# Bidirectional state-space scan and gated convolution block with output projection

A Trainium2 kernel in Tile, and a series of changes to it. Each change is traced through the code, then its result is given.

The kernel takes 18 tiles of 128 tokens (2 context, 16 latent) through input projections, a forward state scan, convolutions, a backward state pass and a gated output projection. The projections split their matrix operands into a high and a low F32R part, and three matmuls per `k` accumulate into PSUM. The last stage visits the tiles in `order` (17 down to 2, then 1 and 0): the first tile is written out by hand before the loop, and the loop adds `k` = 0 to 15 of the current tile into `pso[i]` while the next two tiles are prepared and the previous one is finished. The generators in `last` write the final three row blocks of `GS[1]` while the first tiles are being prepared. Tile's tracked dependencies and the slots of each tag order the engines, and `InOrder` pins the vector, scalar and tensor streams to program order in the last stage.

## The inputs

The reference program's inputs, by name, type and shape:

~~~text
x_prompt: float32 [1, 256, 1024]
x_sample: float32 [1, 2048, 1024]
state_ssd: float32 [1, 1, 2, 16, 64, 128]
c: float32 [1, 1024]
c_ctx: float32 [1024]
w_mod: float32 [1, 1024, 3072]
b_mod: float32 [1, 3072]
g_pre: float32 [1, 1024]
g_post: float32 [1, 1024]
w_in: float32 [1, 1024, 5664]
ssd_conv_w: float32 [1, 5, 1536]
ssd_conv_b: float32 [1, 1536]
ssd_a_log: float32 [1, 2, 16]
ssd_dt_bias: float32 [1, 2, 16]
ssd_d: float32 [1, 16]
ssd_norm_g: float32 [1, 1024]
conf_conv_w: float32 [1, 31, 1024]
conf_conv_b: float32 [1, 1024]
conf_ln_g: float32 [1, 1024]
conf_ln_b: float32 [1, 1024]
w_out: float32 [1, 2048, 1024]
~~~

## The kernel

This version passes the check below. Parts that the changes do not touch are left out, as marked.

~~~python
from contextlib import ExitStack
import concourse.bass as bass
import concourse.tile as tile
from concourse import mybir
from concourse.masks import make_identity
from concourse._compat import with_exitstack
F32 = mybir.dt.float32
F32R = mybir.dt.float32r
BF16 = mybir.dt.bfloat16
AF = mybir.ActivationFunctionType
ALU = mybir.AluOpType
MUL, ADD, SUB, MAX, MIN = ALU.mult, ALU.add, ALU.subtract, ALU.max, ALU.min
PSUM = bass.MemoryType.PSUM
DRAM = bass.MemoryType.DRAM
P = 128
D = 1024
KT = D // P
NH = 16
HD = 64
NT = 18
NCTX = 2
LAT = 2048
EPS = 1e-6
HT = (10, 8)
TOK = (0, 256, 768, 1280, 1792)
BNS = (256, 512, 512, 512, 512)
ORDER = ((1, 2, 0), (3, 4))
SLOT = (0, 1, 2, 2, 1)
RAWO = (2, 260, 772, 130, 642)
NF = 3
PREP = 16
Z0, XBC0, DT0, GA0, GB0, GS0 = 0, 1024, 2560, 2592, 3616, 4640
WCOL = [c + j * 128 for c, n in ((XBC0, 12), (GA0, 8), (GB0, 8), (Z0, 8), (GS0, 8)) for j in range(n)]
NCT = 12
N1 = 1280
N2 = 1152
CW = 31
C_CONVW, C_CONVB, C_GPRE, C_NORMG, C_LNG, C_LNB = 0, 60, 72, 80, 88, 96
C_CONFW, C_CONFB, C_C, C_BSH, C_BSC = 104, 352, 360, 376, 384
NCOL = 392
NEG = -1.0e30
LN_FLOOR = 2.0611536181902037e-09
def merge(a, na, b, nb):
    steps, x, y = [], 0, 0
    for _ in range(na + nb):
        if y * na >= x * nb and x < na or y >= nb:
            steps.append(a)
            x += 1
        else:
            steps.append(b)
            y += 1
    return steps
def take(gen, n):
    for _ in range(n):
        yield next(gen, None)
class InOrder:
    def __init__(self, tc, eng):
        self._tc, self._eng, self.on = tc, eng, False
    def here(self, name, *a, **k):
        return self._tc.keep_in_program_order(getattr(self._eng, name)(*a, **k))
    def __getattr__(self, name):
        f = getattr(self._eng, name)
        if not self.on:
            return f
        return lambda *a, **k: self._tc.keep_in_program_order(f(*a, **k))
@with_exitstack
def backbone_kernel(ctx, tc, xa, xt_in, cols, rows, wconv, conf_b, gp_row, bg_row, state0, w_mod, w_dt, w_in, w_out,
                    y_ctx, y_lat, new_state):
    nc = tc.nc
    G, DMA = nc.gpsimd, nc.sync
    V, S, T = (InOrder(tc, e) for e in (nc.vector, nc.scalar, nc.tensor))
    const = ctx.enter_context(tc.tile_pool(name="const", bufs=1))
    psp = ctx.enter_context(tc.tile_pool(name="psum", bufs=1, space=PSUM))
    drp = ctx.enter_context(tc.tile_pool(name="dram", bufs=1, space=DRAM))
    def bank(tag, name):
        return psp.tile([P, 512], F32, tag=tag, name=name, bufs=3 if tag == "mm" else 5)
    def dram(name, shape):
        return drp.tile(shape, F32, tag=name, name=name)
    XB = [dram(f"xb{h}", [NCT * P, n]) for h, n in ((0, N1), (1, N2))]
    HALO = dram("halo", [NCT, P, 130])
    ZS = [dram(f"zs{h}", [D, HT[h] * P]) for h in range(2)]
    GL = [dram(f"gl{j}", [P, NT * P]) for j in range(KT)]
    GS = [dram(f"gs{h}", [D, HT[h] * P]) for h in range(2)]
    CV = dram("cv", [D, NT * P])
    YP = [dram(f"yp{i}", [P, D]) for i in range(NT)]
    ST = [dram(f"st{i}", [P, D]) for i in range(NT)]
    LT = [dram(f"lt{h}", [HT[h] * 32, P]) for h in range(2)]
    EL = [dram(f"el{h}", [HT[h] * 32, P]) for h in range(2)]
    GGD = dram("ggd", [2, D])
    WHD = [dram(f"whd{t}", [P, D]) for t in range(len(WCOL))]
    WLD = [dram(f"wld{t}", [P, D]) for t in range(len(WCOL))]
    def xb_slice(i, c0, n):
        h = 0 if i < 9 else 1
        off = i * P if i < 2 else (258 + (i - 2) * P if i < 9 else (i - 9) * P)
        return XB[h][c0 * P:(c0 + n) * P, off:off + P].rearrange("(c p) t -> p c t", p=P)
    def place(i):
        return (0, i) if i < HT[0] else (1, i - HT[0])
    def chan_slice(buf, i):
        h, il = place(i)
        return buf[h][:, il * P:(il + 1) * P].rearrange("(c p) t -> p c t", p=P)
    gaps = iter(range(9))
    def gap(pool, n):
        pool.tile([P, n // 4], F32, name=f"gap{next(gaps)}")
    gap(const, 96)
    ident = const.tile([P, P], F32, name="ident")
    make_identity(nc, ident)
    cv = const.tile([P, NCOL], F32, name="cv")
    DMA.dma_start(cv, cols)
    nhalf = const.tile([P, 1], F32, name="nhalf")
    G.memset(nhalf, -0.5)
    ones = const.tile([P, P], F32, name="ones")
    G.memset(ones, 1.0)
    eTb = const.tile([P, NT, NH], F32, name="eTb")
    S1 = const.tile([P, 2, KT], F32, name="S1")
    SH = const.tile([P, 2, KT], F32, name="SH")
    b3 = lambda t: t.rearrange("p (h c) -> p h c", c=HD)
    bh = lambda t: t.unsqueeze(2).to_broadcast([P, 8, HD])
    def rstd_of(pool, ms, name):
        r = pool.tile([P, 1], F32, tag="rstd", name=name, bufs=4)
        G.tensor_tensor(r, ms, nhalf, ALU.pow)
        return r
    def decay_rows(dst, i, d):
        h, il = place(i)
        r0 = il * 32 + d * NH
        for j in range(2):
            src = EL[h][r0:r0 + NH, :].rearrange("(q j) l -> j q l", j=2)[j]
            DMA.dma_start(dst[j * HD:(j + 1) * HD], src.partition_broadcast(HD))
    def state_out(d, Ssrc, out):
        for g in range(2):
            ps = bank("ss", f"so{d}{g}")
            for c in range(4):
                T.transpose(ps[:, c * P:(c + 1) * P], Ssrc[g][:, c * P:(c + 1) * P], ident)
            so = out(f"son{d}{g}")
            S.copy(so, ps)
            DMA.dma_start(new_state[d, g * 8:(g + 1) * 8].rearrange("(c h) p n -> (h p) c n", h=2),
                          so.rearrange("p (c n) -> p c n", n=P))
    def state_in(d, Sdst, st):
        DMA.dma_start(st, state0[d].rearrange("(c h) p n -> (h p) c n", h=2))
        for g in range(2):
            ps = bank("ss", f"si{d}{g}")
            for c in range(4):
                T.transpose(ps[:, c * P:(c + 1) * P], st[:, 4 * g + c, :], ident)
            S.copy(Sdst[g], ps)
    ph_h = ExitStack()
    wp = ph_h.enter_context(tc.tile_pool(name="wp", bufs=1, side="right"))
    evp = ph_h.enter_context(tc.tile_pool(name="evp", bufs=1, side="right"))
    ph_b = [ExitStack() for _ in range(3)]
    hps = [None] * 3
    for b in (2, 1, 0):
        hps[b] = ph_b[b].enter_context(tc.tile_pool(name=f"hp{b}", bufs=1, side="right"))
    ph_a = ExitStack()
    pa = ph_a.enter_context(tc.tile_pool(name="pa", bufs=1))
    ph_c = ExitStack()
    cp = ph_c.enter_context(tc.tile_pool(name="cp", bufs=1, side="right"))
    def ev(name):
        return evp.tile([P, 512], F32, tag="ev", name=name, bufs=3)
    def big(name):
        return cp.tile([P, D], F32, tag="x4", name=name, bufs=3)
    def slab(name):
        return cp.tile([P, 1284], F32, tag="c5", name=name, bufs=5)
    sc = pa.tile([P, 2, 8], F32, name="sc")
    rw = pa.tile([P, 64], F32, name="rw")
    dcol = pa.tile([P, 8], F32, name="dcol")
    nega = pa.tile([P, 32], F32, name="nega")
    cwh = pa.tile([P, 72], F32, name="cwh")
    V.tensor_scalar(cwh, cv[:, 0:72], 0.5, None, MUL)
    cfb2 = pa.tile([P, 8], F32, name="cfb2")
    V.tensor_scalar(cfb2, cv[:, C_CONFB:C_CONFB + 8], 2.0, None, MUL)
    wdr = pa.tile([P, KT, 32], F32, name="wdr")
    eTf = pa.tile([P, NT, NH], F32, name="eTf")
    gap(pa, 32)
    wdt = pa.tile([P, KT * 64 + 64], F32R, name="wdt")
    G.memset(wdt[:, KT * 64:].bitcast(F32), 0.0)
    DT = pa.tile([P, HT[0], 32], F32, name="DT")
    WB = pa.tile([P, NT, 32], F32, name="WB")
    WS = pa.tile([P, NT, 32], F32, name="WS")
    Sf = [pa.tile([P, 512], F32, name=f"Sf{g}") for g in range(2)]
# ... lines 178 to 182 left out
    def load_x(b):
        for i in range(TOK[b] // P, (TOK[b] + BNS[b]) // P):
            xin[i] = cp.tile([P, D], F32, tag="x4", name=f"xin{i}", bufs=3)
            DMA.dma_start(xin[i], xa[i * P:(i + 1) * P, :])
    def modulation(h):
        mp = bank("mm", f"mp{h}")
        for k in range(KT):
            if h == 1 and k in (4, 5):
                wm = None
                if k == 4:
                    wm = pa.tile([P, 2, 512], F32, tag="xT", name=f"wm{h}_{k}", bufs=1)
            elif h == 1 and k > 5:
                wm = cp.tile([P, 2, 512], F32, tag="x4", name=f"wm{h}_{k}", bufs=3)
            else:
                w = 2 if h else 4
                if k % w == 0:
                    wms = hps[0 if h else 2].tile([P, w, 2, 512], F32, tag="ab"[k // w], name=f"wm{h}_{k}")
                wm = wms[:, k % w]
            src = w_mod[k * P:(k + 1) * P, 0:2 * D].rearrange("p (s c) -> p s c", s=2)[:, :, h * 512:(h + 1) * 512]
            if wm is None:
                wm = [pa.tile([P, 512], F32, tag=f"el{e}", name=f"wm{h}_{k}{e}", bufs=1) for e in range(2)]
# ... lines 204 to 226 left out
    def hprep(b, out):
        o, BN = TOK[b], BNS[b]
        nt = BN // P
        hh = hps[SLOT[b]].tile([P, KT, BN], F32R, tag="a", name=f"hh{b}")
        hl = hps[SLOT[b]].tile([P, KT, BN], F32R, tag="b", name=f"hl{b}")
# ... lines 232 to 235 left out
        def load_t(k):
            ts[k] = pa.tile([P, 512], F32, tag=f"lb{k % 2}", name=f"ht{b}_{k}", bufs=4)[:, :BN]
            DMA.dma_start(ts[k], xt_in[k * P:(k + 1) * P, o:o + BN])
# ... lines 239 to 248 left out
        for t in range(nt):
            i = o // P + t
            ms = evp.tile([P, 1], F32, tag="ms", name=f"ms{i}", bufs=4)
# ... lines 252 to 262 left out
        def split(k):
            t = ts.pop(k)
            S.copy(hh[:, k, :], t)
            V.tensor_tensor(hl[:, k, :], t, hh[:, k, :].bitcast(F32), SUB)
# ... lines 267 to 301 left out
    def load_w(half, c0):
        t = WCOL.index(c0)
        wl = wp.tile([P, KT, P], F32R, tag="wl", name=f"wl{c0}_{half}", bufs=3)
        wh = wp.tile([P, KT, P], F32R, tag="wh", name=f"wh{c0}_{half}", bufs=3)
# ... lines 306 to 310 left out
        for u in range(2):
            ks = slice(4 * u, 4 * u + 4)
            wr = wp.tile([P, 4, P], F32, tag="wr", name=f"wr{c0}_{u}", bufs=2)
# ... lines 314 to 327 left out
    def next_w():
        while len(wq) < 3 and wcols:
            wq.append(load_w(*wcols.pop(0)))
        return wq.pop(0)
    def mm_cm(ps, w, h):
        wh, wl = w
        hh, hl = h
        BN = hh.shape[2]
        for k in range(KT):
            T.matmul(ps[:, :BN], wh[:, k, :], hh[:, k, :], start=(k == 0), stop=False)
            T.matmul(ps[:, :BN], wh[:, k, :], hl[:, k, :], start=False, stop=False)
            T.matmul(ps[:, :BN], wl[:, k, :], hh[:, k, :], start=False, stop=(k == KT - 1))
            yield
    def dt_post(half):
        n = HT[half]
        sl = slice(half * HT[0], half * HT[0] + n)
        tb = pa.tile([P, D], F32, tag="xT", name=f"dtb{half}", bufs=1)
        dt = pa.tile([P, 512], F32, tag="yo", name=f"dtv{half}", bufs=1)[:, 0:n * 32].rearrange("p (i h) -> p i h", h=32)
# ... lines 346 to 374 left out
        tri = pa.tile([P, 512], F32, tag="sb", name=f"tri{half}", bufs=1)[:, 0:2 * P].rearrange("p (d l) -> p d l", d=2)
# ... lines 376 to 436 left out
        def tail_step():
            if tails and next(tails[0], 0) == 0:
                tails.pop(0)
                if tails:
                    next(tails[0], 0)
# ... lines 442 to 478 left out
    def gab_unit(half, j, hb):
# ... lines 480 to 492 left out
        if half:
            gl_done.add(j)
    def silu_unit(half, c0, dst, j, hb, order=None):
        w = next_w()
        for b in order or ORDER[half]:
            BN, o = BNS[b], TOK[b] - half * HT[0] * P
            ps = bank("mm", f"sp{half}_{c0}_{j}_{b}")
            yield from mm_cm(ps, w, hb[b])
            th = ev(f"sth{half}_{c0}_{j}_{b}")[:, :BN]
            S.activation(th, ps[:, :BN], AF.Tanh, scale=0.5)
            V.scalar_tensor_tensor(th, th, 1.0, ps[:, :BN], ADD, MUL)
            DMA.dma_start(dst[half][j * P:(j + 1) * P, o:o + BN], th)
    def gate_rows():
        acc = [slab(f"gacc{a}") for a in range(2)]
        for k in range(KT):
            wg = big(f"wg{k}")
            DMA.dma_start(wg, w_mod[k * P:(k + 1) * P, 2 * D:3 * D])
            for a in range(2):
                if k == 0:
                    V.here("tensor_scalar", acc[a][:, :D], wg, sc[:, a, 0:1], None, MUL)
                else:
                    V.here("scalar_tensor_tensor", acc[a][:, :D], wg, sc[:, a, k:k + 1], acc[a][:, :D], MUL, ADD)
            yield
        br = [slab("bgr0")[0:1, :D], slab("bgr1")[0:1, :D]]
        DMA.dma_start(br[0], bg_row)
        DMA.dma_start(br[1], gp_row)
        for a in range(2):
            for n in range(2):
                ps = bank("ss", f"gp{a}{n}")
                cs = slice(n * 512, (n + 1) * 512)
                T.matmul(ps[0:1, :], ones[:, 0:1], acc[a][:, cs], start=True, stop=True)
                o = big(f"gr{a}{n}")[0:1, :512]
                V.tensor_tensor(o, ps[0:1, :], br[0][:, cs], ADD)
# ... lines 526 to 528 left out
    def ctx_conv(j, tile):
# ... lines 530 to 533 left out
        yield
        acc = g[:, 512:768]
        w0 = C_CONFW + j * CW
        V.here("tensor_scalar", acc, g[:, 0:256], cv[:, w0:w0 + 1], cfb2[:, j:j + 1], MUL, ADD)
        for t in range(1, CW):
            V.here("scalar_tensor_tensor", acc, g[:, t:t + 256], cv[:, w0 + t:w0 + t + 1], acc, MUL, ADD)
            if t % 3 == 0:
                yield
        o = g[:, 768:1024]
        S.mul(o, acc, 0.5)
        DMA.dma_start(CV[j * P:(j + 1) * P, 0:256], o)
        yield
    lat_in = {}
    def lat_load(j, lp):
        kd = lp.tile([P, 32, 32], F32, tag="kd", name=f"kd{j}", bufs=2)
        x = lp.tile([P, 32, 64], F32, tag="cx", name=f"cx{j}", bufs=2)
        lat_in[j] = kd, x
        for a in range(4):
            rs = slice(a * 32, (a + 1) * 32)
            src = bass.AP(tensor=wconv.tensor, offset=(j * 4 + a) * 64 * 32, ap=[[32, 32], [1, 1024]])
            DMA.dma_start(kd[rs].rearrange("p r g -> p (r g)"), src)
            DMA.dma_start(x[rs], GL[j][:, 256:].rearrange("(g a) (r w) -> a r g w", a=4, w=64)[a])
    def lat_conv(j, lp, cbb, more):
        if j not in lat_in:
            lat_load(j, lp)
        kd, x = lat_in.pop(j)
        yield
        kt = lp.tile([P, 32, 32], F32, tag="kt", name=f"kt{j}", bufs=1)
# ... lines 562 to 565 left out
        vt = lp.tile([P, 32, 64], F32, tag="cvv", name=f"cvv{j}", bufs=1)
        for h in range(2):
            ps = {a: bank("ss", f"cp{j}_{a}") for a in (2 * h, 2 * h + 1)}
            for q in range(8):
                for u in range(4):
                    for a in ps:
                        rs = slice(a * 32, (a + 1) * 32)
                        T.matmul(ps[a][u * 32:(u + 1) * 32, q * 64:(q + 1) * 64], kt[rs, u * 8 + q, :], x[rs, u * 8 + q, :],
                                 start=True, stop=True)
            yield
# ... lines 576 to 582 left out
    def pass_a(i):
        half, il = place(i)
        xT = pa.tile([P, 8, P], F32, tag="xT", name=f"xT{i}", bufs=1)
        DMA.dma_start(xT, xb_slice(i, 0, 8))
        bc = pa.tile([P, 4, P], F32, tag="bc", name=f"bc{i}", bufs=2)
        DMA.dma_start(bc, xb_slice(i, 8, 4))
        el = {}
        if i != 0:
            for g in range(2):
                el[g] = pa.tile([P, 4, P], F32, tag=f"el{g}", name=f"el{i}{g}", bufs=1)
        E = {}
        def load_lb(g, hq):
            for d in range(2):
                lb = pa.tile([P, 4, P], F32, tag=f"lb{d}", name=f"lb{i}{g}{hq}{d}", bufs=4)
                r0 = il * 32 + d * NH + g * 8 + hq * 4
                S.dma_start(lb.rearrange("p h l -> p (h l)"),
                              LT[half][r0:r0 + 4, :].rearrange("h l -> (h l)").partition_broadcast(P))
                E[g, hq, d] = lb
        def mask(g, hq):
            if i != 0:
                q = 2 * hq
                for j in range(2):
                    rs = slice(j * HD, (j + 1) * HD)
                    S.activation(el[g][rs, q:q + 2, :], E[g, hq, 0][rs, j::2, :], AF.Exp)
            for d in range(2):
                sg = 1 - 2 * d
                G.affine_select(E[g, hq, d], E[g, hq, d], pattern=[[0, 4], [sg, P]], compare_op=ALU.is_ge, fill=NEG,
                                base=0, channel_multiplier=-sg)
        def decay(g, hq):
            for d in range(2):
                lb = E[g, hq, d]
                c = d * NH + g * 8 + hq * 4
                for h in range(4):
                    S.activation(lb[:, h, :], lb[:, h, :], AF.Exp, bias=WB[:, i, c + h:c + h + 1])
        def mix(g, hq):
            a = E[g, hq, 0]
            V.tensor_tensor(a, a, E[g, hq, 1], ADD)
            V.tensor_tensor(a, a, cb[:, g, :].unsqueeze(1).to_broadcast([P, 4, P]), MUL)
        xt, px, py, pst, po = {}, {}, {}, {}, {}
        def x_in(g):
            px[g] = bank("ss", f"px{i}{g}")
            for c in range(4):
                T.transpose(px[g][:, c * P:(c + 1) * P], xT[:, 4 * g + c, :], ident)
        def x_out(g):
            xt[g] = pa.tile([P, 512], F32, tag="xt", name=f"xt{i}{g}", bufs=2)
            S.copy(xt[g], px[g])
        xw = {}
        def weigh(g, d):
            w = pa.tile([P, 512], F32, tag="xw", name=f"xw{i}{g}{d}", bufs=1)
            wh = pa.tile([P, 512], F32R, tag="xwh", name=f"xwh{i}{g}{d}", bufs=2)
            wl = pa.tile([P, 512], F32R, tag="xwl", name=f"xwl{i}{g}{d}", bufs=2)
            c = d * NH + g * 8
            V.tensor_tensor(b3(w), b3(xt[g]), bh(WS[:, i, c:c + 8]), MUL)
            S.copy(wh, w)
            V.tensor_tensor(wl, w, wh.bitcast(F32), SUB)
            xw[g, d] = wh, wl
        def diag(g, hq):
            if hq == 0:
                py[g] = bank("ss", f"py{i}{g}")
            for t in range(4):
                h = hq * 4 + t
                j, q = h % 2, h // 2
                T.matmul(py[g][j * HD:(j + 1) * HD, q * P:(q + 1) * P], xt[g][:, h * HD:(h + 1) * HD],
                         E[g, hq, 0][:, t, :], start=True, stop=True)
        def off(g):
            if i != 0:
                po[g] = bank("ss", f"po{i}{g}")
                for q in range(4):
                    T.matmul(po[g][:, q * P:(q + 1) * P], Sf[g][:, q * P:(q + 1) * P], bc[:, 2 + g, :],
                             start=True, stop=True)
        def state(g, d):
            pst[g, d] = bank("ss", f"pst{i}{g}{d}")
            wh, wl = xw[g, d]
            T.matmul(pst[g, d], bth[:, g, :], wh, start=True, stop=False)
            T.matmul(pst[g, d], bth[:, g, :], wl, start=False, stop=False)
            T.matmul(pst[g, d], btl[:, g, :], wh, start=False, stop=True)
        def carry(g):
            if i != 0:
                V.tensor_tensor(b3(Sf[g]), b3(Sf[g]), bh(eTf[:, i, g * 8:(g + 1) * 8]), MUL)
                w = pa.tile([P, 4, P], F32, tag="yo", name=f"yo{i}{g}", bufs=1)
                V.tensor_tensor(w, po[g].rearrange("p (q l) -> p q l", l=P), el[g], MUL)
                po[g] = w
                V.tensor_tensor(Sf[g], Sf[g], pst[g, 0], ADD)
            else:
                V.tensor_copy(Sf[g], pst[g, 0])
        def keep(g):
            sb = pa.tile([P, 512], F32, tag="sb", name=f"sb{i}{g}", bufs=1)
            S.copy(sb, pst[g, 1])
            DMA.dma_start(ST[i][:, g * 512:(g + 1) * 512], sb)
        yg = {}
        def skip(g):
            yg[g] = pa.tile([P, 4, P], F32, tag="yg", name=f"yg{i}{g}", bufs=2)
            V.tensor_tensor(yg[g], xT[:, 4 * g:4 * g + 4, :],
                            dcol[:, 4 * g:4 * g + 4].unsqueeze(2).to_broadcast([P, 4, P]), MUL)
        def close(g):
            y = yg[g]
            V.tensor_tensor(y, y, py[g].rearrange("p (q l) -> p q l", l=P), ADD)
            if i != 0:
                V.tensor_tensor(y, y, po[g], ADD)
            DMA.dma_start(YP[i][:, g * 512:(g + 1) * 512], y.rearrange("p q l -> p (q l)"))
# ... lines 683 to 694 left out
        bth = pa.tile([P, 2, P], F32R, tag="bth", name=f"bth{i}", bufs=1)
        btl = pa.tile([P, 2, P], F32R, tag="btl", name=f"btl{i}", bufs=1)
        cb = pa.tile([P, 2, P], F32, tag="cb", name=f"cb{i}", bufs=1)
# ... lines 698 to 747 left out
        if i == NCTX - 1:
            state_out(0, Sf, lambda n: pa.tile([P, 512], F32, tag="yo", name=n, bufs=1))
            state_in(0, Sf, big("sti0").rearrange("p (q n) -> p q n", n=P))
            yield
    def scan(tiles):
        gens = [pass_a(i) for i in tiles]
        live, t = [], 0
        while gens or live:
            if gens and t % 7 == 0:
                live.append(gens.pop(0))
            for g in list(live):
                if next(g, 0) == 0:
                    live.remove(g)
            t += 1
            yield
# ... lines 763 to 773 left out
    def chain(gens):
        for g in gens:
            yield from g
    def run(gen):
        for _ in gen:
            pass
    def post(half, nb):
        return chain([gab_unit(half, j, hb) for j in range(8)] + [silu_unit(half, Z0, ZS, j, hb) for j in range(8)]
                     + [silu_unit(half, GS0, GS, j, hb) for j in range(nb)])
# ... lines 783 to 836 left out
    lp = ph_l.enter_context(tc.tile_pool(name="lp", bufs=1, side="right"))
    cbb = lp.tile([P, 8, 32], F32, name="cbb")
# ... lines 839 to 842 left out
    cg = lambda name: lp.tile([P, D], F32, tag="cg", name=name, bufs=2)
    lat = lambda j: lat_conv(j, lp, cbb, gl_done.__contains__)
    extra = chain(f for j in range(4) for f in (lat(2 * j), ctx_conv(j + 4, cg), lat(2 * j + 1)))
    sc_ = scan(range(9, NT))
    run(take(blocks, 24))
    interleave(take(blocks, 24), [sc_] * 4, 24)
# ... lines 849 to 854 left out
    wo1 = ph_1.enter_context(tc.tile_pool(name="wo1", bufs=1))
    gap(wo1, 192)
    p0 = ph_1.enter_context(tc.tile_pool(name="p0", bufs=1))
    WH, WL = {}, {}
    wst = {}
    def wo_load(k, pool):
        WL[k] = pool.tile([P, D], F32R, name=f"wol{k}", tag=f"wol{k}")
        WH[k] = pool.tile([P, D], F32R, name=f"woh{k}", tag=f"woh{k}")
        if k < 9:
            wst[k] = p0.tile([P, D], F32, tag=("yh", "yl")[k % 2], name=f"wst{k}", bufs=2)
        else:
            tag = ("gg", "xr", "o", "o")[k % 4]
            wst[k] = p3.tile([P, D], F32, tag=tag, name=f"wst{k}", bufs=2 if tag == "o" else 1)
        DMA.dma_start(wst[k], w_out[k * P:(k + 1) * P, :])
    def wo_split(k):
        wl, wh, wr = WL[k], WH[k], wst.pop(k)
        if k < 8:
            g = cv[:, C_NORMG + k:C_NORMG + k + 1]
            S.activation(wh, wr, AF.Copy, scale=g)
            V.scalar_tensor_tensor(wl, wr, g, wh.bitcast(F32), MUL, SUB)
        else:
            S.copy(wh, wr)
            V.tensor_tensor(wl, wr, wh.bitcast(F32), SUB)
    y8 = lambda t: t.rearrange("p (q l) -> p q l", l=P)
    Sb = [p0.tile([P, 512], F32, name=f"Sb{g}") for g in range(2)]
    def sum8(out, t, v):
        V.tensor_tensor(t, v[:, 0:4, :], v[:, 4:8, :], ADD)
        V.tensor_tensor(t[:, 0:2, :], t[:, 0:2, :], t[:, 2:4, :], ADD)
        V.tensor_tensor(out, t[:, 0, :], t[:, 1, :], ADD)
        return out
    sl = {}
    def ssd_load(i):
        first = i == NCTX - 1
        t = sl[i] = {}
        if not first:
            t["ct"] = p1.tile([P, 2, P], F32, tag="ct", name=f"ct{i}", bufs=1)
            DMA.dma_start(t["ct"], xb_slice(i, 10, 2))
            t["el"] = p1.tile([P, 8, P], F32, tag="el", name=f"elb{i}", bufs=1)
            decay_rows(t["el"], i, 1)
        t["y"] = p1.tile([P, 8, P], F32, tag="y", name=f"y{i}", bufs=2)
        DMA.dma_start(t["y"].rearrange("p q l -> p (q l)"), YP[i])
        t["z"] = p1.tile([P, 8, P], F32, tag="z", name=f"z{i}", bufs=2)
        DMA.dma_start(t["z"], chan_slice(ZS, i))
    def st_load(i):
        sl[i]["st"] = p1.tile([P, D], F32, tag="st", name=f"stl{i}", bufs=1)
        DMA.dma_start(sl[i]["st"], ST[i])
    def state_mm(i):
        if i != NCTX - 1:
            sl[i]["po"] = [bank("ss", f"qo{i}{g}") for g in range(2)]
            for g, po in enumerate(sl[i]["po"]):
                for q in range(4):
                    T.matmul(po[:, q * P:(q + 1) * P], Sb[g][:, q * P:(q + 1) * P], sl[i]["ct"][:, g, :],
                             start=True, stop=True)
    def state_decay(i, g):
        if i != NCTX - 1:
            for h in range(8):
                cs = slice(h * HD, (h + 1) * HD)
                S.activation(Sb[g][:, cs], Sb[g][:, cs], AF.Copy, scale=eTb[:, i, 8 * g + h:8 * g + h + 1])
    def state_add(i):
        for g in range(2):
            sg = sl[i]["st"][:, g * 512:(g + 1) * 512]
            if i == NCTX - 1:
                V.tensor_copy(Sb[g], sg)
            else:
                V.tensor_tensor(Sb[g], Sb[g], sg, ADD)
    def y_state(i):
        if i != NCTX - 1:
            el, y = sl[i]["el"], sl[i]["y"]
            for g, po in enumerate(sl[i]["po"]):
                gs = slice(4 * g, 4 * g + 4)
                V.tensor_tensor(el[:, gs, :], el[:, gs, :], y8(po), MUL)
            V.tensor_tensor(y, y, el, ADD)
    def y_gate(i):
        y, z = sl[i]["y"], sl[i]["z"]
        V.tensor_tensor(y, y, z, MUL)
        S.activation(z, y, AF.Square)
    def y_sum(i):
        z = sl[i]["z"]
        zr = p1.tile([P, P], F32, tag="zr", name=f"zr{i}", bufs=1)
        return sl[i]["y"], sum8(zr, z[:, 0:4, :], z)
    rows8 = lambda t: t.unsqueeze(1).to_broadcast([P, 8, P])
    def ssd_scale(i, y, pb):
        V.tensor_tensor(y, y, rows8(pb[:, 0:P]), MUL)
    def norms(i, yz, nq):
        pm = bank("ss", f"pm{i}")
        src = [(c, e, t[1]) for c, e, t in ((0, 4.0 * EPS, yz), (1, EPS, nq)) if t]
        for c, e, t in src:
            T.matmul(pm[:, c:c + 1], t, ones[:, 0:1], start=True, stop=True)
        rs = []
        for c, e, t in src:
            ms = p1.tile([P, 1], F32, tag=f"ms{c}", name=f"yms{i}{c}", bufs=2)
            V.tensor_scalar(ms, pm[:, c:c + 1], 1.0 / D, e, MUL, ADD)
            rs.append((c, rstd_of(p1, ms, f"yr{i}{c}")))
        return rs
    def spread(i, rs):
        pb = bank("ss", f"pn{i}")
        for c, r in rs:
            T.matmul(pb[:, c * P:(c + 1) * P], r.to_broadcast([P, P]), ident, start=True, stop=True)
        return pb
    def hl(pool, tag, bufs, i, y):
        yh = pool.tile([P, 8, P], F32R, tag=tag + "h", name=f"{tag}h{i}", bufs=bufs)
        yl = pool.tile([P, 8, P], F32R, tag=tag + "l", name=f"{tag}l{i}", bufs=bufs)
        S.copy(yh, y)
        return yh, yl, y
    def lo(t):
        V.tensor_tensor(t[1], t[2], t[0].bitcast(F32), SUB)
    for k in range(6):
        wo_load(k, wo1)
        wo_split(k)
        run(take(blocks, 5))
    state_in(1, Sb, p0.tile([P, 8, P], F32, tag="yl", name="sti1", bufs=2))
    p1 = ph_1.enter_context(tc.tile_pool(name="p1", bufs=1))
    order = list(range(NT - 1, NCTX - 1, -1)) + [1, 0]
    gg = {}
    def load_gg(a):
        t = p3.tile([P, D], F32, tag="gg", name=f"gg{a}", bufs=1)
        DMA.dma_start(t, GGD[a].partition_broadcast(P))
        gg[a] = t
    def conf_load(i):
        n = p2.tile([P, 8, P], F32, tag="cn", name=f"cn{i}", bufs=2)
        DMA.dma_start(n, CV[:, i * P:(i + 1) * P].rearrange("(c p) t -> p c t", p=P))
        return n
    def conf_sum(i, n):
        v = p2.tile([P, 8, P], F32, tag="v", name=f"v{i}", bufs=2)
        return v, sum8(v[:, 0, :], v[:, 0:4, :], n)
    def conf_mean(i, t):
        mean = bank("ss", f"cm{i}")[:, 0:P]
        T.matmul(mean, ones, t, start=True, stop=True)
        return mean
    def conf_centre(n, mean):
        V.scalar_tensor_tensor(n, rows8(mean), -1.0 / D, n, MUL, ADD)
    def conf_square(v, n):
        S.activation(v, n, AF.Square)
        return v
    def conf_sqsum(i, v):
        return v, sum8(p2.tile([P, P], F32, tag="nq", name=f"nq{i}", bufs=1), v[:, 0:4, :], v)
    def gs_load(i):
        gs = p2.tile([P, 8, P], F32, tag="gs", name=f"gsl{i}", bufs=1)
        DMA.dma_start(gs, chan_slice(GS, i))
        return gs
    def conf_scale(n, pb):
        V.tensor_tensor(n, n, rows8(pb[:, P:2 * P]), MUL)
    def conf_silu(n, v):
        for k in range(8):
            S.activation(v[:, k, :], n[:, k, :], AF.Silu, bias=cv[:, C_LNB + k:C_LNB + k + 1],
                         scale=cv[:, C_LNG + k:C_LNG + k + 1])
    def conf_gate(v, gs):
        V.scalar_tensor_tensor(v, v, 0.5, gs, MUL, MUL)
    def out_part(pso, hl, k0, k1, ns=(0, 1)):
        a, b = hl[:2]
        for k in range(k0, k1):
            for m, (lhs, w) in enumerate(((a, WH[k]), (a, WL[k]), (b, WH[k]))):
                for n in ns:
                    T.matmul(pso[n], lhs[:, k % 8, :], w[:, n * 512:(n + 1) * 512],
                             start=(k == 0 and m == 0), stop=(k == 15 and m == 2))
    fin = {}
    def finish_squares(i):
        x = p3.tile([P, D], F32, tag="xr", name=f"xr{i}", bufs=1)
        DMA.dma_start(x, xa[i * P:(i + 1) * P, :])
        o = p3.tile([P, D], F32, tag="o", name=f"o{i}", bufs=2)
        ms = p3.tile([P, 2], F32, tag="ms2", name=f"oms{i}", bufs=2)
        for n in range(2):
            S.activation(o[:, n * 512:(n + 1) * 512], pso[i][n], AF.Square, accum_out=ms[:, n:n + 1])
        fin[i] = x, o, ms
    def finish_power(i):
        x, o, ms = fin[i]
        V.tensor_tensor(ms[:, 0:1], ms[:, 0:1], ms[:, 1:2], ADD)
        V.tensor_scalar(ms[:, 0:1], ms[:, 0:1], 1.0 / D, EPS, MUL, ADD)
        fin[i] = x, o, rstd_of(p3, ms[:, 0:1], f"or{i}")
    def finish_gate(i):
        x, o, r = fin[i]
        g = gg[1 if i < NCTX else 0]
        for n in range(2):
            cs = slice(n * 512, (n + 1) * 512)
            V.scalar_tensor_tensor(o[:, cs], pso[i][n], r, g[:, cs], MUL, MUL)
    def finish_add(i, halves=False):
        x, o, r = fin.pop(i)
        dst = y_ctx[i * P:(i + 1) * P, :] if i < NCTX else y_lat[(i - NCTX) * P:(i - NCTX + 1) * P, :]
        for cs in (slice(0, 512), slice(512, D)) if halves else (slice(0, D),):
            V.tensor_tensor(o[:, cs], o[:, cs], x[:, cs], ADD)
            DMA.dma_start(dst[:, cs], o[:, cs])
    pso = {}
    def banks(i):
        pso[i] = [bank("ss" if i % 2 and q else "mm", f"op{i}_{q}") for q in range(2)]
    i = order[0]
    wo2 = ph_1.enter_context(tc.tile_pool(name="wo2", bufs=1))
    run(take(blocks, 5))
    ssd_load(i)
    st_load(i)
    state_mm(i)
    y_state(i)
    y_gate(i)
    yz = y_sum(i)
    for g in range(2):
        state_decay(i, g)
    state_add(i)
    i1 = order[1]
    ssd_load(i1)
    st_load(i1)
    run(take(blocks, 5))
    for k in range(6, 9):
        wo_load(k, wo2)
        wo_split(k)
        run(take(blocks, 8))
    run(blocks)
    last = [silu_unit(1, GS0, GS, j, hb, (4, 3)) for j in range(5, 8)]
    for b in range(2):
        for m, u in enumerate(last):
            run(take(u, 8))
            if b == 0 and m == 1:
                rs = norms(i, yz, None)
                state_mm(i1)
                y_state(i1)
                y_gate(i1)
            if b == 0 and m == 2:
                ssd_scale(i, yz[0], spread(i, rs))
                yh = hl(p0, "y", 2, i, yz[0])
                lo(yh)
                yz = y_sum(i1)
                for g in range(2):
                    state_decay(i1, g)
                ph_b[1].close()
                p2 = ph_1.enter_context(tc.tile_pool(name="p2", bufs=1))
                nn = [conf_load(i), conf_load(i1)]
                vv = [conf_sum(j, n) for j, n in zip((i, i1), nn)]
                for (v, t), j, n in zip(vv, (i, i1), nn):
                    conf_centre(n, conf_mean(j, t))
                    conf_square(v, n)
                nq = conf_sqsum(i, vv[0][0])
            if b == 1 and m == 0:
                rs = norms(i, None, nq)
                nq = conf_sqsum(i1, vv[1][0])
            if b == 1 and m == 1:
                n, v = nn[0], vv[0][0]
                conf_scale(n, spread(i, rs))
                conf_silu(n, v)
                ssd_load(order[2])
            if b == 1 and m == 2:
                gs0, v0, n = gs_load(i), v, nn[1]
    for u in last:
        run(u)
    ph_b[2].close()
    ph_h.close()
    p3 = ph_1.enter_context(tc.tile_pool(name="p3", bufs=1))
    wo4 = ph_1.enter_context(tc.tile_pool(name="wo4", bufs=1, side="right"))
    for k in range(9, 13):
        wo_load(k, wo4)
    n2 = conf_load(order[2])
    def out_seg(i, y, p, k0, k1):
        out_part(pso[i], y, k0, min(k1, 8))
        out_part(pso[i], p, max(k0, 8), k1)
    V.on = S.on = T.on = True
    i, nxt, nx2 = order[:3]
    banks(i)
    out_part(pso[i], yh, 0, 1)
    rs = norms(nxt, yz, nq)
    out_part(pso[i], yh, 1, 4)
    state_add(nxt)
    pb = spread(nxt, rs)
    st_load(nx2)
    out_part(pso[i], yh, 4, 5)
    state_mm(nx2)
    ssd_scale(nxt, yz[0], pb)
    yhn = hl(p0, "y", 2, nxt, yz[0])
    conf_gate(v0, gs0)
    pt = hl(p2, "p", 1, i, v0)
    gs = gs_load(nxt)
    conf_scale(n, pb)
    lo(yhn)
    lo(pt)
    out_part(pso[i], yh, 5, 8)
    for k in (9, 10):
        wo_split(k)
        wo_load(k + 4, wo4)
    v = nq[0]
    conf_silu(n, v)
    out_part(pso[i], pt, 8, 9)
    v2, t = conf_sum(nx2, n2)
    wo_split(11)
    wo_load(15, wo4)
    for k in range(12, 15):
        wo_split(k)
    load_gg(0)
    out_part(pso[i], pt, 9, 12)
    mean = conf_mean(nx2, t)
    y_state(nx2)
    state_decay(nx2, 0)
    wo_split(15)
    conf_centre(n2, mean)
    conf_square(v2, n2)
    out_part(pso[i], pt, 12, 16)
    conf_gate(v, gs)
    y_gate(nx2)
    state_decay(nx2, 1)
    gs = gs_load(nx2)
    nq = conf_sqsum(nx2, v2)
    yz = y_sum(nx2)
    ssd_load(order[3])
    n, n2 = n2, conf_load(order[3])
    yh = yhn
    for a, i in enumerate(order[1:], 1):
        last = a + 1 == NT
        e = {1: 4, 2: 2}.get(a, 0)
        nxt = order[a + 1] if a + 1 < NT else None
        nx2 = order[a + 2] if a + 2 < NT else None
        banks(i)
        pt = hl(p2, "p", 1, i, v)
        out_seg(i, yh, pt, 0, 1 + e)
        rs = None if last else norms(nxt, yz, nq)
        finish_squares(order[a - 1])
        lo(pt)
        out_seg(i, yh, pt, 1 + e, 4 + e)
        if nxt is not None:
            state_add(nxt)
            pb = spread(nxt, rs)
        if nx2 is not None:
            st_load(nx2)
            v2, t = conf_sum(nx2, n2)
        finish_power(order[a - 1])
        out_seg(i, yh, pt, 4 + e, 5 + e)
        if nx2 is not None:
            state_mm(nx2)
        if nxt is not None:
            y = yz[0]
            ssd_scale(nxt, y, pb)
            yhn = hl(p0, "y", 2, nxt, y)
            conf_scale(n, pb)
            v = nq[0]
            conf_silu(n, v)
        out_seg(i, yh, pt, 5 + e, 8 + e)
        if nx2 is not None:
            mean = conf_mean(nx2, t)
        if nxt is not None:
            lo(yhn)
        if order[a - 1] == 1:
            load_gg(1)
        finish_gate(order[a - 1])
        out_seg(i, yh, pt, 8 + e, 10 + e)
        if a + 2 == NT:
            state_out(1, Sb, lambda n: p1.tile([P, D], F32, tag="z", name=n, bufs=2)[:, 0:512])
        if nx2 is not None:
            y_state(nx2)
            state_decay(nx2, 0)
            conf_centre(n2, mean)
            conf_square(v2, n2)
        if nxt is not None:
            conf_gate(v, gs)
        if nx2 is not None:
            y_gate(nx2)
            state_decay(nx2, 1)
            gs = gs_load(nx2)
            nq = conf_sqsum(nx2, v2)
        finish_add(order[a - 1])
        if nx2 is not None:
            yz = y_sum(nx2)
        if a + 3 < NT:
            ssd_load(order[a + 3])
            n, n2 = n2, conf_load(order[a + 3])
        else:
            n = n2
        if last:
            out_part(pso[i], pt, 10, 16, (0,))
            out_part(pso[i], pt, 10, 16, (1,))
        else:
            out_seg(i, yh, pt, 10 + e, 16)
            yh = yhn
    finish_squares(i)
    finish_power(i)
    finish_gate(i)
    finish_add(i, True)
    V.on = S.on = T.on = False
    ph_1.close()
_SHAPES = [((NCTX * P, D), "float32"), ((LAT, D), "float32"), ((2, NH, HD, P), "float32")]
def kernel(**inputs):
    import numpy as np
    import concourse.bacc as _bacc
    from concourse.bass_utils import run_bass_kernel_spmd as _run
    a = {k: np.asarray(v) for k, v in inputs.items()}
    chan = lambda v, n: v.reshape(n, P).T
    cols = np.concatenate(
        [
            a["ssd_conv_w"][0].T.reshape(NCT, P, 5).transpose(1, 0, 2).reshape(P, NCT * 5),
            chan(a["ssd_conv_b"][0], NCT),
            chan(a["g_pre"][0], 8),
            chan(a["ssd_norm_g"][0], 8),
            chan(a["conf_ln_g"][0], 8),
            chan(a["conf_ln_b"][0], 8),
            a["conf_conv_w"][0].T.reshape(8, P, CW).transpose(1, 0, 2).reshape(P, 8 * CW),
            chan(a["conf_conv_b"][0], 8),
            chan(a["c"][0], 8),
            chan(a["c_ctx"], 8),
            chan(a["b_mod"][0, :D], 8),
            chan(a["b_mod"][0, D:2 * D], 8),
        ],
        axis=1,
    )
    wpad = np.zeros((D, 64), a["conf_conv_w"].dtype)
    wpad[:, 16:16 + CW] = a["conf_conv_w"][0].T
    wconv = wpad.reshape(8, 32, 4, 64).transpose(0, 2, 3, 1)
    xa = np.concatenate([a["x_prompt"][0], a["x_sample"][0]], axis=0)
    part = lambda c, n: a["w_in"][0][:, c:c + n].reshape(KT, P, n).transpose(1, 0, 2).reshape(P, KT * n)
    arrays = {
        "xa": xa,
        "xt": xa.T,
        "cols": cols,
        "rows": np.concatenate([a["ssd_dt_bias"][0].reshape(-1), a["ssd_a_log"][0].reshape(-1), a["ssd_d"][0]]),
        "wconv": wconv,
        "conf_b": a["conf_conv_b"][0],
        "gp_row": a["g_post"],
        "bg_row": a["b_mod"][:, 2 * D:],
        "state0": a["state_ssd"][0, 0],
        "w_mod": a["w_mod"][0],
        "w_dt": part(DT0, 32),
        "w_in": np.concatenate([part(c, P) for c in WCOL], axis=0),
        "w_out": a["w_out"][0],
    }
    arrays = {f"in_{k}": np.ascontiguousarray(v) for k, v in arrays.items()}
    nc = _bacc.Bacc("TRN2", target_bir_lowering=False, num_devices=1, dynamic_dma_scratch_size=512)
    args = [nc.dram_tensor(k, v.shape, mybir.dt.from_np(v.dtype), kind="ExternalInput").ap() for k, v in arrays.items()]
    for i, (shape, dtype) in enumerate(_SHAPES):
        args.append(nc.dram_tensor(f"out_{i}", shape, mybir.dt.from_np(np.dtype(dtype)), kind="ExternalOutput").ap())
    with tile.TileContext(nc, schedule_with_timeline_sim=True) as tc:
        backbone_kernel(tc, *args)
    r = _run(nc, [arrays], core_ids=[0])
    o = [r.results[0][f"out_{i}"] for i in range(3)]
    return o[0].reshape(1, NCTX * P, D), o[1].reshape(1, LAT, D), o[2].reshape(1, 1, 2, NH, HD, P)
~~~

## The check

Each version is built for the chip and then run in the instruction-level simulator with its race detector on. The run must end, and the outputs must be finite and agree with the reference within bounds. A version can fail by a data race (a PSUM bank conflict among them), a semaphore race, a deadlock, NaN or inf, wrong values, a read of memory that it has not written, or a refusal by the build. The simulator fills memory that was never written with NaN and refuses most reads of bytes that still belong to an earlier tile. Tile gives a tile its slot at its first write; tiles of one tag take their slots in the order in which the code first writes them, while other ready work may be reordered; a deadlock over slots is found when the kernel is built.

## Change 1, to the kernel above

~~~diff
--- before.py
+++ after.py
@@ -1204,7 +1204,8 @@
             state_decay(nx2, 1)
             gs = gs_load(nx2)
             nq = conf_sqsum(nx2, v2)
-        finish_add(order[a - 1])
+        if a:
+            finish_add(order[a - 1])
         if nx2 is not None:
             yz = y_sum(nx2)
         if a + 3 < NT:
@@ -1216,13 +1217,14 @@
             out_part(pso[i], pt, 10, 16, (0,))
             out_part(pso[i], pt, 10, 16, (1,))
         else:
-            out_seg(i, yh, pt, 10 + e, 16)
+            out_part(pso[i], pt, 10, 16)
             yh = yhn
     finish_squares(i)
     finish_power(i)
     finish_gate(i)
     finish_add(i, True)
     V.on = S.on = T.on = False
+    state_out(1, Sb, lambda n: p1.tile([P, D], F32, tag="z", name=n, bufs=2)[:, 0:512])
     ph_1.close()
 _SHAPES = [((NCTX * P, D), "float32"), ((LAT, D), "float32"), ((2, NH, HD, P), "float32")]
 def kernel(**inputs):
~~~

The change puts `finish_add` under `if a:`, ends each non-last tile with `out_part(pso[i], pt, 10, 16)` instead of `out_seg(i, yh, pt, 10 + e, 16)`, and adds a `state_out` call after the loop. Two things are to be checked: whether each `k` from 0 to 15 enters `pso[i]` exactly once for every `a`, and whether both `state_out` calls write the same final `Sb` to `new_state[1]`.

For `a` = 1, `e` is 4, and the five `out_seg` calls left in the loop cover `k` 0–4, 5–7, 8, 9–11 and 12–13. Then `out_part(pso[i], pt, 10, 16)` issues 10, 11, 12 and 13 again. For `a` = 2, `e` is 2: the calls cover 0–2, 3–5, 6, 7–9 and 10–11, and 10 and 11 are issued again. Only `k == 0` sets `start`. The Trainium skill's PSUM page says that a matmul without that flag adds where the written bit is set, so the repeated products count twice. From `a` = 3 on, `e` is 0 and each `k` enters once. The `if a:` changes nothing, since `enumerate` starts at 1.

At `a` = 16 `state_add(nxt)`, with `nxt` = 0, precedes the first `state_out(1, Sb, ...)`. At `a` = 17 `nxt` and `nx2` are `None`, so `Sb` stays as it is, and the second call writes the same values while `p1` is still open.

`new_state` is right. Tiles 16 and 15, which are `y_lat` rows 1792–1919 and 1664–1791, come from wrong sums.

Verdict: it gives wrong values.

Result: the version gave wrong values.

~~~text
output 0 (1, 256, 1024): relative error 6.238e-07 (under 2e-2 is asked for); farthest at (0, 99, 969): -5.4313063621521 for -5.431295871734619
output 1 (1, 2048, 1024): relative error 4.772e-02 (under 2e-2 is asked for); farthest at (0, 1779, 834): -2.6666908264160156 for -0.9576750993728638
output 2 (1, 1, 2, 16, 64, 128): relative error 5.045e-06 (under 2e-2 is asked for); farthest at (0, 0, 0, 2, 20, 38): 1.3911105394363403 for 1.3911212682724
~~~

## Change 2, to the kernel above

~~~diff
--- before.py
+++ after.py
@@ -509,9 +509,9 @@
             DMA.dma_start(wg, w_mod[k * P:(k + 1) * P, 2 * D:3 * D])
             for a in range(2):
                 if k == 0:
-                    V.here("tensor_scalar", acc[a][:, :D], wg, sc[:, a, 0:1], None, MUL)
+                    V.tensor_scalar(acc[a][:, :D], wg, sc[:, a, 0:1], None, MUL)
                 else:
-                    V.here("scalar_tensor_tensor", acc[a][:, :D], wg, sc[:, a, k:k + 1], acc[a][:, :D], MUL, ADD)
+                    V.scalar_tensor_tensor(acc[a][:, :D], wg, sc[:, a, k:k + 1], acc[a][:, :D], MUL, ADD)
             yield
         br = [slab("bgr0")[0:1, :D], slab("bgr1")[0:1, :D]]
         DMA.dma_start(br[0], bg_row)
@@ -534,9 +534,9 @@
         yield
         acc = g[:, 512:768]
         w0 = C_CONFW + j * CW
-        V.here("tensor_scalar", acc, g[:, 0:256], cv[:, w0:w0 + 1], cfb2[:, j:j + 1], MUL, ADD)
+        V.tensor_scalar(acc, g[:, 0:256], cv[:, w0:w0 + 1], cfb2[:, j:j + 1], MUL, ADD)
         for t in range(1, CW):
-            V.here("scalar_tensor_tensor", acc, g[:, t:t + 256], cv[:, w0 + t:w0 + t + 1], acc, MUL, ADD)
+            V.scalar_tensor_tensor(acc, g[:, t:t + 256], cv[:, w0 + t:w0 + t + 1], acc, MUL, ADD)
             if t % 3 == 0:
                 yield
         o = g[:, 768:1024]
~~~

The change issues the accumulation instructions of `gate_rows` and `ctx_conv` as plain `V` calls instead of through `V.here`, so their program order is no longer pinned. Two things are to be checked: whether tracked dependencies on `acc` alone keep each accumulation chain in order, and whether the `x4` and `c5` slots are still released in an order that lets every later tile get one.

At `k == 0` a `tensor_scalar` writes `acc[a]`. In each of the seven later steps a `scalar_tensor_tensor` reads `acc[a][:, :D]` and writes it back. In `ctx_conv` one `tensor_scalar` and 30 `scalar_tensor_tensor` instructions do the same on `g[:, 512:768]`. The Trainium skill's Vector page states that consecutive Vector instructions need a semaphore for a read after a write. Tile records that edge between each pair of neighbours and orders the pair by it, so each chain is fixed without a pin. The chains for `a` = 0 and 1 use separate tiles and may interleave freely.

`x4` has three slots, and `wg` of each `k` has two readers, which need only that tile, `sc` and the previous `acc`. So each `wg` frees its slot without waiting for a later tile of the tag. In `c5`, `acc[0]`, `acc[1]`, `bgr0` and `bgr1` are first written in that order, as before. The 31 instructions of `ctx_conv` write only the tile `g` and read only it, `cv` and `cfb2`. Dropping the pins removes edges and adds none, and tiles of one tag are still first written in code order, so a slot that came free in the kernel above still comes free.

Verdict: it passes the check.

Result: the version passed the check.

## Change 3, to the kernel above

~~~diff
--- before.py
+++ after.py
@@ -1181,17 +1181,16 @@
             conf_scale(n, pb)
             v = nq[0]
             conf_silu(n, v)
-        out_seg(i, yh, pt, 5 + e, 8 + e)
+        out_part(pso[i], yh, 5, 8)
         if nx2 is not None:
             mean = conf_mean(nx2, t)
         if nxt is not None:
             lo(yhn)
-        if order[a - 1] == 1:
-            load_gg(1)
-        finish_gate(order[a - 1])
-        out_seg(i, yh, pt, 8 + e, 10 + e)
-        if a + 2 == NT:
-            state_out(1, Sb, lambda n: p1.tile([P, D], F32, tag="z", name=n, bufs=2)[:, 0:512])
+        if a:
+            if order[a - 1] == 1:
+                load_gg(1)
+            finish_gate(order[a - 1])
+        out_part(pso[i], pt, 8, 10)
         if nx2 is not None:
             y_state(nx2)
             state_decay(nx2, 0)
~~~

The change replaces two `out_seg` calls in the loop with `out_part` calls over fixed ranges 5–8 and 8–10, puts `finish_gate` under `if a:`, and removes the `state_out` call. Two things are to be checked: whether `new_state[1]` is still written from `Sb`, and whether the ranges issued into `pso[i]` cover each `k` exactly once for every value of `e`.

`Sb` is allocated from `p0`, and every line from there to the end of the kernel is printed. Among those lines the one call that carries `Sb` to `new_state[1]` is `state_out(1, Sb, ...)` under `if a + 2 == NT:`, and the diff deletes it. The printed call in `pass_a` passes `d` = 0 and `Sf`. `new_state[1]` therefore never receives the final `Sb`: its 16 × 64 × 128 elements, half of that output, keep the NaN with which the simulator fills unwritten memory.

For `a` = 1, `e` is 4: the calls before cover `k` 0–4, 5–7 and 8, the new ones add 5–7 and 8–9, and the last `out_seg` adds 14–15. So 5 to 8 enter twice and 10 to 13 are missing. For `a` = 2, `e` is 2: 0–2, 3–5 and 6 are followed by 5–7, 8–9 and 12–15, so 5 and 6 enter twice and 10 and 11 are missing.

This second fault gives `y_lat` wrong but finite rows in tiles 16 and 15. The check first asks that outputs be finite, and `new_state` already breaks that.

Verdict: it produces NaN or inf.

Result: the version produced NaN or inf.

~~~text
output 0 (1, 256, 1024): relative error 6.238e-07 (under 2e-2 is asked for); farthest at (0, 99, 969): -5.4313063621521 for -5.431295871734619
output 1 (1, 2048, 1024): relative error 8.206e-02 (under 2e-2 is asked for); farthest at (0, 1779, 834): 2.2095980644226074 for -0.9576750993728638
output 2 (1, 1, 2, 16, 64, 128): relative error nan (under 2e-2 is asked for); farthest at (0, 0, 1, 0, 0, 0): nan for 0.004922686144709587; 131072 of 262144 elements are not finite
~~~

## Change 4, on top of change 2

~~~diff
--- before.py
+++ after.py
@@ -856,18 +856,11 @@
     gap(wo1, 192)
     p0 = ph_1.enter_context(tc.tile_pool(name="p0", bufs=1))
     WH, WL = {}, {}
-    wst = {}
-    def wo_load(k, pool):
-        WL[k] = pool.tile([P, D], F32R, name=f"wol{k}", tag=f"wol{k}")
-        WH[k] = pool.tile([P, D], F32R, name=f"woh{k}", tag=f"woh{k}")
-        if k < 9:
-            wst[k] = p0.tile([P, D], F32, tag=("yh", "yl")[k % 2], name=f"wst{k}", bufs=2)
-        else:
-            tag = ("gg", "xr", "o", "o")[k % 4]
-            wst[k] = p3.tile([P, D], F32, tag=tag, name=f"wst{k}", bufs=2 if tag == "o" else 1)
-        DMA.dma_start(wst[k], w_out[k * P:(k + 1) * P, :])
-    def wo_split(k):
-        wl, wh, wr = WL[k], WH[k], wst.pop(k)
+    def load_wo(k, pool):
+        wl = pool.tile([P, D], F32R, name=f"wol{k}", tag=f"wol{k}")
+        wh = pool.tile([P, D], F32R, name=f"woh{k}", tag=f"woh{k}")
+        wr = p0.tile([P, D], F32, tag=("yh", "yl")[k % 2], name=f"wst{k}", bufs=2)
+        DMA.dma_start(wr, w_out[k * P:(k + 1) * P, :])
         if k < 8:
             g = cv[:, C_NORMG + k:C_NORMG + k + 1]
             S.activation(wh, wr, AF.Copy, scale=g)
@@ -875,6 +868,7 @@
         else:
             S.copy(wh, wr)
             V.tensor_tensor(wl, wr, wh.bitcast(F32), SUB)
+        WH[k], WL[k] = wh, wl
     y8 = lambda t: t.rearrange("p (q l) -> p q l", l=P)
     Sb = [p0.tile([P, 512], F32, name=f"Sb{g}") for g in range(2)]
     def sum8(out, t, v):
@@ -959,8 +953,7 @@
     def lo(t):
         V.tensor_tensor(t[1], t[2], t[0].bitcast(F32), SUB)
     for k in range(6):
-        wo_load(k, wo1)
-        wo_split(k)
+        load_wo(k, wo1)
         run(take(blocks, 5))
     state_in(1, Sb, p0.tile([P, 8, P], F32, tag="yl", name="sti1", bufs=2))
     p1 = ph_1.enter_context(tc.tile_pool(name="p1", bufs=1))
@@ -1053,8 +1046,7 @@
     st_load(i1)
     run(take(blocks, 5))
     for k in range(6, 9):
-        wo_load(k, wo2)
-        wo_split(k)
+        load_wo(k, wo2)
         run(take(blocks, 8))
     run(blocks)
     last = [silu_unit(1, GS0, GS, j, hb, (4, 3)) for j in range(5, 8)]
@@ -1088,90 +1080,44 @@
                 n, v = nn[0], vv[0][0]
                 conf_scale(n, spread(i, rs))
                 conf_silu(n, v)
-                ssd_load(order[2])
             if b == 1 and m == 2:
-                gs0, v0, n = gs_load(i), v, nn[1]
+                gs = gs_load(i)
+                conf_gate(v, gs)
+                n = nn[1]
+                gs = gs_load(i1)
     for u in last:
         run(u)
     ph_b[2].close()
     ph_h.close()
     p3 = ph_1.enter_context(tc.tile_pool(name="p3", bufs=1))
     wo4 = ph_1.enter_context(tc.tile_pool(name="wo4", bufs=1, side="right"))
-    for k in range(9, 13):
-        wo_load(k, wo4)
+    for k in range(9, 16):
+        load_wo(k, wo4)
+    load_gg(0)
+    ssd_load(order[2])
     n2 = conf_load(order[2])
-    def out_seg(i, y, p, k0, k1):
-        out_part(pso[i], y, k0, min(k1, 8))
-        out_part(pso[i], p, max(k0, 8), k1)
     V.on = S.on = T.on = True
-    i, nxt, nx2 = order[:3]
-    banks(i)
-    out_part(pso[i], yh, 0, 1)
-    rs = norms(nxt, yz, nq)
-    out_part(pso[i], yh, 1, 4)
-    state_add(nxt)
-    pb = spread(nxt, rs)
-    st_load(nx2)
-    out_part(pso[i], yh, 4, 5)
-    state_mm(nx2)
-    ssd_scale(nxt, yz[0], pb)
-    yhn = hl(p0, "y", 2, nxt, yz[0])
-    conf_gate(v0, gs0)
-    pt = hl(p2, "p", 1, i, v0)
-    gs = gs_load(nxt)
-    conf_scale(n, pb)
-    lo(yhn)
-    lo(pt)
-    out_part(pso[i], yh, 5, 8)
-    for k in (9, 10):
-        wo_split(k)
-        wo_load(k + 4, wo4)
-    v = nq[0]
-    conf_silu(n, v)
-    out_part(pso[i], pt, 8, 9)
-    v2, t = conf_sum(nx2, n2)
-    wo_split(11)
-    wo_load(15, wo4)
-    for k in range(12, 15):
-        wo_split(k)
-    load_gg(0)
-    out_part(pso[i], pt, 9, 12)
-    mean = conf_mean(nx2, t)
-    y_state(nx2)
-    state_decay(nx2, 0)
-    wo_split(15)
-    conf_centre(n2, mean)
-    conf_square(v2, n2)
-    out_part(pso[i], pt, 12, 16)
-    conf_gate(v, gs)
-    y_gate(nx2)
-    state_decay(nx2, 1)
-    gs = gs_load(nx2)
-    nq = conf_sqsum(nx2, v2)
-    yz = y_sum(nx2)
-    ssd_load(order[3])
-    n, n2 = n2, conf_load(order[3])
-    yh = yhn
-    for a, i in enumerate(order[1:], 1):
+    for a, i in enumerate(order):
         last = a + 1 == NT
-        e = {1: 4, 2: 2}.get(a, 0)
         nxt = order[a + 1] if a + 1 < NT else None
         nx2 = order[a + 2] if a + 2 < NT else None
         banks(i)
         pt = hl(p2, "p", 1, i, v)
-        out_seg(i, yh, pt, 0, 1 + e)
+        out_part(pso[i], yh, 0, 1)
         rs = None if last else norms(nxt, yz, nq)
-        finish_squares(order[a - 1])
+        if a:
+            finish_squares(order[a - 1])
         lo(pt)
-        out_seg(i, yh, pt, 1 + e, 4 + e)
+        out_part(pso[i], yh, 1, 4)
         if nxt is not None:
             state_add(nxt)
             pb = spread(nxt, rs)
         if nx2 is not None:
             st_load(nx2)
             v2, t = conf_sum(nx2, n2)
-        finish_power(order[a - 1])
-        out_seg(i, yh, pt, 4 + e, 5 + e)
+        if a:
+            finish_power(order[a - 1])
+        out_part(pso[i], yh, 4, 5)
         if nx2 is not None:
             state_mm(nx2)
         if nxt is not None:
@@ -1181,17 +1127,16 @@
             conf_scale(n, pb)
             v = nq[0]
             conf_silu(n, v)
-        out_seg(i, yh, pt, 5 + e, 8 + e)
+        out_part(pso[i], yh, 5, 8)
         if nx2 is not None:
             mean = conf_mean(nx2, t)
         if nxt is not None:
             lo(yhn)
-        if order[a - 1] == 1:
-            load_gg(1)
-        finish_gate(order[a - 1])
-        out_seg(i, yh, pt, 8 + e, 10 + e)
-        if a + 2 == NT:
-            state_out(1, Sb, lambda n: p1.tile([P, D], F32, tag="z", name=n, bufs=2)[:, 0:512])
+        if a:
+            if order[a - 1] == 1:
+                load_gg(1)
+            finish_gate(order[a - 1])
+        out_part(pso[i], pt, 8, 10)
         if nx2 is not None:
             y_state(nx2)
             state_decay(nx2, 0)
@@ -1204,7 +1149,8 @@
             state_decay(nx2, 1)
             gs = gs_load(nx2)
             nq = conf_sqsum(nx2, v2)
-        finish_add(order[a - 1])
+        if a:
+            finish_add(order[a - 1])
         if nx2 is not None:
             yz = y_sum(nx2)
         if a + 3 < NT:
@@ -1216,13 +1162,14 @@
             out_part(pso[i], pt, 10, 16, (0,))
             out_part(pso[i], pt, 10, 16, (1,))
         else:
-            out_seg(i, yh, pt, 10 + e, 16)
+            out_part(pso[i], pt, 10, 16)
             yh = yhn
     finish_squares(i)
     finish_power(i)
     finish_gate(i)
     finish_add(i, True)
     V.on = S.on = T.on = False
+    state_out(1, Sb, lambda n: p1.tile([P, D], F32, tag="z", name=n, bufs=2)[:, 0:512])
     ph_1.close()
 _SHAPES = [((NCTX * P, D), "float32"), ((LAT, D), "float32"), ((2, NH, HD, P), "float32")]
 def kernel(**inputs):
~~~

The change merges `wo_load` and `wo_split` into `load_wo`, loads all remaining weights before the loop, folds the first tile into the loop, and moves `state_out` after it. Two things are to be checked: whether the two-slot `yh` and `yl` tags can serve `wst` while `yh` is live, and whether `v`, `n`, `gs`, `nq` and `yz` hold the right tiles on entry at `a` = 0.

`load_wo` puts even `k` in `yh` and odd `k` in `yl`. Tile 17's `hl` and `lo(yh)` take one of the two slots of each tag. Then `wst` 10, 12, 14 and 9, 11, 13, 15 pass one by one through the other slot, each read only by its own `S.copy` and `V.tensor_tensor`, which wait for nothing in the loop. Tile 16's pair takes that slot at `a` = 0. Tile 15's pair follows at `a` = 1 in tile 17's slot, whose last readers, `out_part(pso[i], yh, 5, 8)` at `a` = 0, stand earlier. No request waits for a later line.

At `b == 1`, `m == 2` each unit of `last` has been resumed 16 times. The ninth resume issues its block 4 write to `GS[1]`, so both `gs_load` calls follow those writes. `conf_gate(v, gs)` finishes `v` for tile 17 and frees the one `gs` slot for tile 16. `n`, `nq` and `yz` hold tile 16, as `norms(nxt, yz, nq)` and `conf_scale(n, pb)` need at `a` = 0. The fixed ranges add each `k` once, and `Sb` is final after `state_add` at `a` = 16.

Verdict: it passes the check.

Result: the version passed the check.

## Change 5, on top of change 4

~~~diff
--- before.py
+++ after.py
@@ -56,8 +56,6 @@
 class InOrder:
     def __init__(self, tc, eng):
         self._tc, self._eng, self.on = tc, eng, False
-    def here(self, name, *a, **k):
-        return self._tc.keep_in_program_order(getattr(self._eng, name)(*a, **k))
     def __getattr__(self, name):
         f = getattr(self._eng, name)
         if not self.on:
@@ -1068,6 +1066,7 @@
                 ph_b[1].close()
                 p2 = ph_1.enter_context(tc.tile_pool(name="p2", bufs=1))
                 nn = [conf_load(i), conf_load(i1)]
+                gs = gs_load(i)
                 vv = [conf_sum(j, n) for j, n in zip((i, i1), nn)]
                 for (v, t), j, n in zip(vv, (i, i1), nn):
                     conf_centre(n, conf_mean(j, t))
@@ -1080,8 +1079,6 @@
                 n, v = nn[0], vv[0][0]
                 conf_scale(n, spread(i, rs))
                 conf_silu(n, v)
-            if b == 1 and m == 2:
-                gs = gs_load(i)
                 conf_gate(v, gs)
                 n = nn[1]
                 gs = gs_load(i1)
~~~

The change deletes `InOrder.here`, moves `gs_load(i)` up beside the `conf_load` calls, and moves `conf_gate(v, gs)` and `gs_load(i1)` to the `b == 1 and m == 1` step. Two things are to be checked: whether the single `gs` slot is free when `gs_load(i1)` takes it, and whether every `GS` row that the two loads read has been written by `last` earlier in the code.

The tag `gs` has `bufs=1`. Its first tile is read by `conf_gate(v, gs)`, which now stands two lines above `gs = gs_load(i1)`. The second load therefore gets the slot once that read is done, and the slot makes no circle.

`last` holds units `j` = 5, 6, 7, which write rows 640–1023 of `GS[1]`, block 4 first (columns 512–1023). `take(u, 8)` resumes a unit eight times, and `mm_cm` yields eight times per block. After pass `b` = 0 all three units are paused at that eighth yield, before `S.activation(th, ...)` and before the `DMA.dma_start` into `dst`. At `b == 0`, `m == 2` the moved `gs_load(i)` reads columns 896–1023 of all 1024 rows, although 384 of them are unwritten. Tile orders conflicting accesses in code order, so the later writes wait for this read instead of feeding it, and the load takes in NaN.

`gs_load(i1)` has the same fault: at `b == 1`, `m == 1` unit 7 has not had its ninth resume, so rows 896–1023 are missing. The tile 17 load stands first in the code and is met first.

Verdict: it produces NaN or inf.

Result: the version produced NaN or inf.

~~~text
NonfiniteError: gs1_77 has 49152 nan elements, 37.5%
~~~

## Change 6, to the kernel above

~~~diff
--- before.py
+++ after.py
@@ -1186,12 +1186,11 @@
             mean = conf_mean(nx2, t)
         if nxt is not None:
             lo(yhn)
-        if order[a - 1] == 1:
-            load_gg(1)
-        finish_gate(order[a - 1])
-        out_seg(i, yh, pt, 8 + e, 10 + e)
-        if a + 2 == NT:
-            state_out(1, Sb, lambda n: p1.tile([P, D], F32, tag="z", name=n, bufs=2)[:, 0:512])
+        if a:
+            if order[a - 1] == 1:
+                load_gg(1)
+            finish_gate(order[a - 1])
+        out_part(pso[i], pt, 8, 10)
         if nx2 is not None:
             y_state(nx2)
             state_decay(nx2, 0)
@@ -1204,7 +1203,8 @@
             state_decay(nx2, 1)
             gs = gs_load(nx2)
             nq = conf_sqsum(nx2, v2)
-        finish_add(order[a - 1])
+        if a:
+            finish_add(order[a - 1])
         if nx2 is not None:
             yz = y_sum(nx2)
         if a + 3 < NT:
~~~

The change replaces `out_seg(i, yh, pt, 8 + e, 10 + e)` with `out_part(pso[i], pt, 8, 10)`, puts `finish_gate` and `finish_add` under `if a:`, and removes the `state_out` call from the loop. Two things are to be checked: whether the segments around the new call add each `k` to `pso[i]` exactly once when `e` is nonzero, and whether `new_state[1]` is still written.

For `a` = 1, `e` is 4: the calls before cover `k` 0–4, 5–7, 8 and 9–11. The new `out_part(pso[i], pt, 8, 10)` issues 8 and 9 again, and the last `out_seg` adds 14–15, so 12 and 13 never enter. For `a` = 2, `e` is 2: 0–2, 3–5, 6 and 7–9 are followed by 8–9 again and by 12–15, so 10 and 11 never enter. From `a` = 3 on, `e` is 0 and the ranges join. Tiles 16 and 15 of `y_lat` get wrong, finite sums. Both `if a:` lines change nothing, because `a` starts at 1.

`Sb` holds the final backward state after `state_add(nxt)` at `a` = 16. Every line after its allocation is printed, and the only one that sends it out is the deleted `state_out(1, Sb, ...)`. The call in `pass_a` writes `new_state[0]` from `Sf`. So `new_state[1]`, half of the third output, stays at the simulator's NaN fill.

The check asks for finite outputs before it compares values, so the missing state decides ahead of the wrong sums.

Verdict: it produces NaN or inf.

Result: the version produced NaN or inf.

~~~text
output 0 (1, 256, 1024): relative error 6.238e-07 (under 2e-2 is asked for); farthest at (0, 99, 969): -5.4313063621521 for -5.431295871734619
output 1 (1, 2048, 1024): relative error 6.643e-02 (under 2e-2 is asked for); farthest at (0, 1821, 799): 0.527832567691803 for 3.0054032802581787
output 2 (1, 1, 2, 16, 64, 128): relative error nan (under 2e-2 is asked for); farthest at (0, 0, 1, 0, 0, 0): nan for 0.004922686144709587; 131072 of 262144 elements are not finite
~~~
